# A change to a kernel

A Trainium2 kernel in raw Bass. Each change is traced through the code before it is run; then its result is given, and at the end why.

## The inputs

From the reference program:

~~~python
D_MODEL = 1024
BATCH = 1
SEQ = 512
DEPTH = 1
N_HEADS_A = 8
HEAD_DIM_A = 64
N_IDX_HEADS = 16
IDX_DIM = 64
TOPK_MAX = 256
N_HEADS_B = 8
QK_NOPE_DIM = 64
QK_ROPE_DIM = 32
V_DIM_B = 64
Q_LORA = 384
KV_LORA = 256
D_MIX = N_HEADS_A * HEAD_DIM_A + N_HEADS_B * V_DIM_B
D_FF = 2816
ROPE_THETA = 10000.0
EPS = 1e-6
Q_BLOCK = 128
PROJ_SIZES = (
    N_HEADS_A * HEAD_DIM_A,
    HEAD_DIM_A,
    HEAD_DIM_A,
    N_IDX_HEADS * IDX_DIM,
    IDX_DIM,
    N_IDX_HEADS,
    Q_LORA,
    KV_LORA,
    QK_ROPE_DIM,
)
D_PROJ = sum(PROJ_SIZES)
CTX_LEN = 256
GRID_W = 64
D_CONV = 1024
CONV_W = 3
N_Q_HEADS = 8
N_KV_HEADS = 2
HEAD_DIM = 128
GROUP = N_Q_HEADS // N_KV_HEADS
N_MOD = 9
Q_W = N_Q_HEADS * HEAD_DIM
KV_W = N_KV_HEADS * HEAD_DIM
PIECE_WIDTHS = (D_CONV, D_CONV, D_CONV, Q_W, KV_W, KV_W, 2 * D_MODEL)
D_IN = int(sum(PIECE_WIDTHS))
SPLITS = tuple(int(s) for s in np.cumsum(PIECE_WIDTHS)[:-1])
_drawn_inputs = setup_inputs
def setup_inputs(seed=0):
    out = dict(first_inputs(seed))
    for name, value in second_inputs(seed + 1).items():
        if name != "x":
            out[name + "_2"] = value
    return out
def setup_inputs(seed=0):
    import zlib
    import numpy as np
    out = dict(_drawn_inputs(seed))
    spreads = {}
    factors = {'g_q_lat': 5.279,
     'g_kv_lat': 3.717,
     'ctx_2': 8.0,
     'c_ctx_2': 3.475,
     'b_mod_2': 2.702,
     'norm1_g_2': 3.57,
     'norm3_g_2': 3.589,
     'q_norm_g_2': 8.0,
     'k_norm_g_2': 8.0}
    for name, (base, spread) in spreads.items():
        noise = np.random.default_rng([zlib.crc32(name.encode()), seed]).standard_normal(out[name].shape)
        drawn = base * np.exp(spread * noise) if base else spread * noise
        out[name] = __import__('jax').numpy.asarray(drawn.astype(out[name].dtype))
    for name, factor in factors.items():
        out[name] = (out[name] * factor).astype(out[name].dtype)
    return out
~~~

## The kernel

This version passes the check below. Parts that the changes do not touch are left out, as marked.

~~~python
import concourse.bass as bass
from concourse import mybir
from contextlib import ExitStack
P = 128
F32 = mybir.dt.float32
F32R = mybir.dt.float32r
ACT = mybir.ActivationFunctionType
ALU = mybir.AluOpType
AX = mybir.AxisListType
ds = bass.ds
T, TC, D, DFF = 512, 256, 1024, 2816
KD = D // P
# ... lines 13 to 16 left out
NMOD = 9
# ... lines 18 to 28 left out
for _name, _n in (("g_ffn1", 8), ("g_mix", 8), ("g_ffn2", 8), ("g_final", 8), ("g_q_lat", 3), ("g_kv_lat", 2),
                  ("norm1", 8), ("norm2", 8), ("norm3", 8), ("final", 8), ("q_norm", 1), ("k_norm", 1),
                  ("b_mod", NMOD * KD), ("conv", 24), ("c", 8), ("c_ctx", 8)):
    VEC[_name] = (_at, _n)
    _at += _n
NVEC = _at
class Count:
    def __init__(self, sem):
        self.sem, self.n, self.turn = sem, 0, 0
    def inc(self, ins):
        self.n += 1
        return ins.then_inc(self.sem, 1)
    def settle(self, eng, ins):
        self.inc(ins)
        eng.wait_ge(self.sem, self.turn + self.n)
def build(nc, inp, out):
    ctx = ExitStack()
    with ctx:
        def sb(name, shape, dt=F32, st=ctx):
            return st.enter_context(nc.sbuf_tensor(name, shape, dt))
        def sem(name):
            return ctx.enter_context(nc.semaphore(name))
# ... lines 51 to 56 left out
        ident, ones = sb("ident", [P, P]), sb("ones", [P, P])
        vecs = sb("vecs", [P, NVEC])
# ... lines 59 to 61 left out
        RB = sb("RB", [P, T])
        CV2 = sb("CV2", [P, KD, 2])
        MOD = sb("MOD", [P, NMOD * KD, 2])
# ... lines 65 to 71 left out
        MW = [sb(f"MW{s}", [P, KD, P], F32, ff) for s in range(2)]
# ... lines 73 to 104 left out
        MH, ML = sb("MH", [P, KD, T], F32R, mix), sb("ML", [P, KD, T], F32R, mix)
        mix.close()
        QT = sb("QT", [P, HC, T], F32, a2)
        KT = sb("KT", [P, KVC, TK], F32, a2)
        V2 = sb("V2", [P, TK // P, KVC * P], F32, a2)
        PT2 = sb("PT2", [P, TK // P, 4, P], F32, a2)
        TX = sb("TX", [P, 2, T], F32, a2)
        PX = sb("PX", [P, P], F32, a2)
        a2.close()
        PS = ctx.enter_context(nc.psum_tensor("PS", [P, 8 * 512], F32))
        B = [PS[:, i * 512:(i + 1) * 512] for i in range(8)]
        G, U, CG, CU = (B[0], B[2]), (B[1], B[3]), (B[4], B[6]), (B[5], B[7])
        w_loaded = [sem(f"w_loaded{s}") for s in range(2)]
        w_hi, w_lo = sem("w_hi"), sem("w_lo")
        pe_done = sem("pe_done")
        psum_free = sem("psum_free")
        h_split = sem("h_split")
        gate_done = sem("gate_done")
# ... lines 123 to 128 stand in the diff
        rope_y, rope_mm, rope_out = sem("rope_y"), sem("rope_mm"), sem("rope_out")
        lat_out = sem("lat_out")
        a_loaded = sem("a_loaded")
        ix_mm, ix_relu, ix_acc = sem("ix_mm"), sem("ix_relu"), sem("ix_acc")
        v_zero, v_mm, v_out = sem("v_zero"), sem("v_mm"), sem("v_out")
        pj_mm, pj_y, pj_sw, pj_out = sem("pj_mm"), sem("pj_y"), sem("pj_sw"), sem("pj_out")
        at_s, at_m, at_e, at_r, at_t, at_c = (sem(f"at_{c}") for c in "smertc")
        at_v, at_h, at_o = sem("at_v"), sem("at_h"), sem("at_o")
        conv_s = sem("conv_s")
        y_split, y_part = sem("y_split"), sem("y_part")
        ga_done = sem("ga_done")
        hn_sq, hn_mm, hn_rms, hn_z, hn_sw, hn_out = (sem(f"hn_{c}") for c in ("sq", "mm", "rms", "z", "sw", "out"))
        b_loaded = sem("b_loaded")
        v2_mm, v2_out = sem("v2_mm"), sem("v2_out")
        at2_s, at2_m, at2_e, at2_r, at2_t, at2_c = (sem(f"at2_{c}") for c in "smertc")
        at2_v, at2_h, at2_o = sem("at2_v"), sem("at2_h"), sem("at2_o")
        mix_s = sem("mix_s")
        ctx_loaded, ctx_tp, ctx_out = sem("ctx_loaded"), sem("ctx_tp"), sem("ctx_out")
        act_s, dve_s, pool_s, c2_s = sem("act_s"), sem("dve_s"), sem("pool_s"), sem("c2_s")
        out_s = sem("out_s")
        def vec(name, k=0):
            return vecs[:, VEC[name][0] + k:VEC[name][0] + k + 1]
# ... lines 151 to 154 left out
        def plan_ffn():
            return [(plan(c), plan(KD // 2)) for c in CHUNKS]
        def loaded(b0, u, i=0):
            return i * 32 + 16 * sum(dmas[(b0 + u) % 2:b0 + u + 1:2])
        ffn1 = plan_ffn()
        w_in_b = [plan(1, 4 if j == 4 else 1 if j == 9 else 2) for j in range(10)][0]
        v_b, pj_b = plan(1), plan(2, 3)
        wo_b = plan(KD // 2)
        ffn2 = plan_ffn()
        ffn3 = plan_ffn()
        conv_b, bg_b, gc_b, ga_b = plan(KD), plan(KD // 2), plan(KD), plan(KD // 2)
        q_b, k_b, v2_b = plan(HC // 2), plan(1), plan(1)
        ba_b, wo2_b = plan(KD // 2), plan(KD // 2)
        ffn4 = plan_ffn()
        NB = len(dmas)
        NF = DFF // P
        G0 = {"ffn1": 0, "ffn2": NF, "ffn3": 2 * NF, "conv": 3 * NF, "gc": 3 * NF + KD, "ffn4": 3 * NF + 2 * KD}
# ... lines 172 to 177 stand in the diff
        HALVED = ((2, 0), (2, 1), (8, 0))
        block = ctx.enter_context(nc.Block())
        def stage(eng, b0, n, straight=False):
            lead = n if straight else 2 if b0 == 0 else 0
            for j in range(lead):
                yield b0 + j, j, (b0 + j) % 2, (loaded(b0, j + 1) if b0 + j + 1 < len(dmas) else None)
            if lead < n:
                with eng.Fori(0, (n - lead) // 2) as i:
                    for u in range(lead, lead + 2):
                        yield i * 2 + (b0 + u), i * 2 + u, (b0 + u) % 2, i * 32 + loaded(b0, u + 1)
        def after(b, n):
            return None if isinstance(b, int) and b + n < 1 else b + n
        def wait(eng, s, value):
            if value is not None:
                eng.wait_ge(s, value)
        norms = []
        class Norm:
# ... lines 195 to 204 left out
        def items_of(n):
            found = []
            for half, t in enumerate(W_IN_TILES[2 * n:2 * n + 2]):
# ... lines 208 to 215 left out
        COPIED = [[h for h, t in enumerate(W_IN_TILES[2 * n:2 * n + 2]) if t[0] != "lat"] for n in range(10)]
# ... lines 217 to 252 left out
        norm2 = Norm(x_src, KD, T, lambda k: vec("g_ffn2", k), n_dst,
                     ready=lambda k: (psum_free, wo_b + k // 2 + 1))
# ... lines 255 to 259 left out
        def modulated(which, src, tok, dst, ready):
            i, v = MODULATED[which][1] - 1, MODULATED[which][2]
            return Norm(src, KD, tok, lambda k: GS[:, which, k:k + 1], dst,
                        shift=lambda k: MOD[:, i * KD + k, v:v + 1], ready=ready)
# ... lines 264 to 272 left out
        def hn_of(b):
            return [i for i, h in enumerate(HN) if h[0] == b]
        def hn_waves(b):
            return [hn_of(b)[w:w + 2] for w in range(0, len(hn_of(b)), 2)]
        def hn_bank(i):
            b, other, half, tok = HN[i][:4]
            return (G, U)[half][(b + other) % 2][:, 0:tok]
        UNITS2 = [(g, q, e) for g in range(KVC) for q in range(NT) for e in range(4)]
        @block.sync
        def _(sp):
            sp.dma_start(XIN[:, :, :], inp["x"][0].rearrange("(t p) d -> p t d", p=P)).then_inc(x_loaded, 16)
            for dst, src in ((ident, "ident"), (vecs, "vecs")):
                sp.dma_start(dst[:, :], inp[src]).then_inc(c_loaded, 16)
            def weights(w, k0, kn, c0, n):
                return w[k0 * P:(k0 + kn) * P, :].rearrange("(k p) n -> p k n", p=P)[:, :, ds(c0, n)]
            def mods(b0, j, s, m0):
                if m0 is None:
                    return
# ... lines 291 to 297 stand in the diff
                for b, j, s, _ in stage(sp, b0, n):
                    wait(sp, w_lo, after(b, -1))
                    raw = RAW[s][:, :].rearrange("p (h k c) -> p h k c", h=2, k=KD)
                    sp.dma_start(raw[:, 0], weights(wg, 0, KD, j * P + cg, P)).then_inc(w_loaded[s], 16)
                    sp.dma_start(raw[:, 1], weights(wu, 0, KD, j * P + cu, P)).then_inc(w_loaded[s], 16)
                    mods(b0, j, s, m0)
            def pairs(b0, n, w, k0, kn, c0, straight=False, m0=None):
                for b, j, s, _ in stage(sp, b0, n, straight):
                    wait(sp, w_lo, after(b, -1))
                    raw = RAW[s][:, 0:kn * 2 * P].rearrange("p (k c) -> p k c", k=kn)
                    h = kn // 2
                    sp.dma_start(raw[:, 0:h], weights(w, k0, h, j * (2 * P) + c0, 2 * P)).then_inc(w_loaded[s], 16)
                    sp.dma_start(raw[:, h:kn], weights(w, k0 + h, kn - h, j * (2 * P) + c0, 2 * P))\
                        .then_inc(w_loaded[s], 16)
                    mods(b0, j, s, m0)
            def ffn(stages, wg, cg, wu, cu, wd, last=False, m0=None):
                k0 = 0
                for c, (kn, (bg, bd)) in enumerate(zip(CHUNKS, stages)):
                    gate_up(bg, kn, wg, cg + k0 * P, wu, cu + k0 * P, m0)
                    m1 = None if m0 is None else m0 + kn
                    pairs(bd, KD // 2, wd, k0, kn, 0, last and c == 2, m1)
                    m0 = None if m0 is None else m1 + KD // 2
                    k0 += kn
            ffn(ffn1, inp["w1_gate"][0], 0, inp["w1_up"][0], 0, inp["w1_down"][0], m0=M0["ffn1"])
            w_in, w_uq, w_ukv = inp["w_in"][0], inp["w_uq"][0], inp["w_ukv"][0]
            for n in range(10):
                b = w_in_b + n
                s = b % 2
                sp.wait_ge(w_lo, b - 1)
                raw = RAW[s][:, :].rearrange("p (h k c) -> p h k c", h=2, k=KD)
                for half, (name, j, c) in enumerate(W_IN_TILES[2 * n:2 * n + 2]):
                    for c0, width, at in (MISC if name == "misc" else ((c, P, 0),)):
                        sp.dma_start(raw[:, half, :, at:at + width],
# ... lines 331 to 336 stand in the diff
            s = v_b % 2
            sp.wait_ge(w_lo, v_b - 1)
            for k in range(2):
                sp.dma_start(RAW[s][:, k * 512:(k + 1) * 512].rearrange("p (h c) -> p h c", h=HB),
                             w_ukv[k * P:(k + 1) * P].rearrange("p (h c) -> p h c", h=HB)[:, :, 64:128])\
                    .then_inc(w_loaded[s], 16)
            for n in range(2):
                b = pj_b + n
                s = b % 2
                sp.wait_ge(w_lo, b - 1)
                sp.dma_start(RAW[s][:, 0:1152].rearrange("p (k c) -> p k c", k=3),
                             w_uq[:, n * 384:(n + 1) * 384].rearrange("(k p) n -> p k n", p=P)).then_inc(w_loaded[s], 16)
                for k in range(2):
                    sp.dma_start(RAW[s][:, 1152 + k * 256:1408 + k * 256].rearrange("p (h c) -> p h c", h=4),
                                 w_ukv[k * P:(k + 1) * P].rearrange("p (h c) -> p h c", h=HB)[:, 4 * n:4 * n + 4, 0:64])\
                        .then_inc(w_loaded[s], 16)
            pairs(wo_b, KD // 2, inp["w_out"][0], 0, KD, 0, m0=M0["wo"])
# ... lines 354 to 359 stand in the diff
            pairs(bg_b, KD // 2, w_in2, 0, KD, 0)
            gate_up(gc_b, KD, w_in2, 4608, inp["w_branch_conv_2"][0], 0)
            pairs(ga_b, KD // 2, w_in2, 0, KD, 4608 + D)
            sp.wait_ge(pe_done, ga_b)
            sp.dma_start(TX[:, :, :], inp["rope128"]).then_inc(b_loaded, 16)
            sp.dma_start(PX[:, :], inp["perms"][:, 0, :]).then_inc(b_loaded, 16)
            pairs(q_b, HC // 2, w_in2, 0, KD, 3072)
            pairs(k_b, 1, w_in2, 0, KD, 4096, True)
            pairs(v2_b, 1, w_in2, 0, KD, 4352, True)
            pairs(ba_b, KD // 2, inp["w_branch_attn_2"][0], 0, KD, 0)
            pairs(wo2_b, KD // 2, inp["w_out_2"][0], 0, KD, 0)
            ffn(ffn4, w2, 0, w2, DFF, inp["ffn2_w_out_2"][0], True)
            sp.wait_ge(tp_out, 32 * 2)
            sp.dma_start(out[0].rearrange("(t p) d -> p t d", p=P), XIN[:, :, :]).then_inc(out_s, 16)
            sp.wait_ge(out_s, 16)
        @block.tensor
        def _(pe):
            def transposes(src_of, no, first_waits):
# ... lines 378 to 381 left out
            def norm(m, banks_free):
                for k in range(m.n):
                    if k == 0:
                        wait(pe, psum_free, banks_free)
                    pe.wait_ge(norm_sq, m.base + k + 1)
                    pe.matmul(B[7][:, 0:m.tok], ones[:, :], SA[:, k % 2, 0:m.tok],
                              start=k == 0, stop=k == m.n - 1).then_inc(norm_mm, 1)
            def begin(b):
                pe.wait_ge(w_lo, b + 1)
                wait(pe, psum_free, after(b, -1))
            def tile(outs, wt, xs, kn, ready=None):
                for k in range(kn):
                    if ready is not None:
                        pe.wait_ge(ready[0], ready[1] + k + 1)
                    wh, wl = wt(k)
                    for o, (xh, xl) in zip(outs, xs):
                        pe.matmul(o, wh, xh(k), start=k == 0, stop=False)
                        pe.matmul(o, wh, xl(k), start=False, stop=False)
                    for o, (xh, xl) in zip(outs, xs):
                        last = pe.matmul(o, wl, xh(k), start=False, stop=k == kn - 1)
                return last
            def part(h, l, a, b):
                return (lambda k: h[:, k, a:b]), (lambda k: l[:, k, a:b])
            def mods(b0, j, s, m0):
# ... lines 406 to 415 stand in the diff
                    begin(b)
                    for half in range(2):
                        def wt(k):
                            c = (half * KD + k) * P
                            return WH[s][:, c:c + P], WL[s][:, c:c + P]
                        if half and xu:
# ... lines 422 to 430 stand in the diff
                    for half in range(2):
                        def wt(k):
# ... lines 433 to 441 stand in the diff
            XCS = XS + [part(NH, NL, T, T + TC)]
            HS = [part(HH, HL, 0, T)]
            HCS = HS + [part(HH, HL, T, T + TC)]
            def ffn(stages, m, h0, xs, hs, banks, last=False, m0=None):
                for c, (kn, (bg, bd)) in enumerate(zip(CHUNKS, stages)):
                    gate_up(bg, kn, xs, banks, (norm_lo, m.low) if c == 0 else None, m0)
                    m1 = None if m0 is None else m0 + kn
                    pairs(bd, KD // 2, hs, banks, kn, (h_split, h0), last and c == 2, m1)
                    m0 = None if m0 is None else m1 + KD // 2
                    h0 += kn
            pe.wait_ge(c_loaded, 32)
            pe.wait_ge(x_loaded, 16)
# ... lines 454 to 460 stand in the diff
                for i, (kind, half, _) in enumerate(ITEMS[n], ITEM0[n]):
                    y = COPY0[n] + COPIED[n].index(half)
                    src = SA[:, y % 2, 0:T]
                    pe.wait_ge(rope_y, y + 1)
                    if i >= 2:
                        pe.wait_ge(rope_out, i - 1)
                    o = B[4 + i % 2]
                    if kind in ("wi", "va"):
                        for t in range(NT):
                            last = pe.transpose(o[:, t * P:(t + 1) * P], src[:, t * P:(t + 1) * P], ident[:, :])
                    else:
                        if kind == "twice":
                            pe.matmul(B[6 + i % 2][:, :], PERM[:, 1, :], src, start=True, stop=True)
                        p = {"rope": 0, "twice": 2, "kr": 3}[kind]
                        last = pe.matmul(o[:, :], PERM[:, p, :], src, start=True, stop=True)
                    last.then_inc(rope_mm, 1)
            for n in range(10):
# ... lines 478 to 590 left out
            pairs(wo_b, KD // 2, XS, xb, KD, m0=M0["wo"])
            norm(norm2, ffn2[0][0])
            ffn(ffn2, norm2, H0["ffn2"], XS, HS, xb, m0=M0["ffn2"])
# ... lines 594 to 603 left out
            ffn(ffn3, norm_c1, H0["ffn3"], XCS, HCS, xcb)
# ... lines 605 to 607 left out
            gate_up(conv_b, KD, XS, xb, (norm_lo, norm_x2.low))
            pairs(bg_b, KD // 2, XS, xb, KD)
            gate_up(gc_b, KD, XS, xb, None, xu=[part(YH, YL, 0, T)], ready_u=(y_split, 0))
            pairs(ga_b, KD // 2, XS, xb, KD)
            def head_sums(b):
                for i in hn_of(b):
# ... lines 614 to 617 left out
                    pe.matmul(B[4 + i % 2][:, 0:tok], ones[:, :], SA[:, i % 2, 0:tok], start=True, stop=True)\
# ... lines 619 to 709 left out
            ffn(ffn4, norm_x3, H0["ffn4"], XS, HS, xb, True)
# ... lines 711 to 714 left out
        def _(act):
            def split(s, at, b):
                act.wait_ge(w_loaded[1 - s], at)
                wait(act, pe_done, after(b, 0))
                act.activation(WH[1 - s][:, :], RAW[1 - s][:, :], ACT.Copy).then_inc(w_hi, 1)
            def norm(m):
                for k in range(m.n):
                    act.wait_ge(*m.ready(k))
                    if k >= 2:
                        act.wait_ge(norm_mm, m.base + k - 1)
                    act.activation(SA[:, k % 2, 0:m.tok], m.src(k), ACT.Square).then_inc(norm_sq, 1)
                act.wait_ge(norm_mm, m.base + m.n)
                act.activation(RB[:, 0:m.tok], B[7][:, 0:m.tok], ACT.Sqrt, bias=eps[:, :],
                               scale=1.0 / (m.n * P)).then_inc(norm_rms, 1)
                if m.dst:
                    for k in range(m.n):
                        act.wait_ge(norm_x, m.base + k + 1)
                        act.activation(m.dst(k)[0], VA[:, k % 2, 0:m.tok], ACT.Copy).then_inc(norm_hi, 1)
            def mods(b0, j, s, m0):
                if m0 is None:
# ... lines 735 to 751 stand in the diff
                        split(s, at, b)
                    mods(b0, j, s, m0)
            def ffn(stages, tok, last=False, m0=None):
                for c, (kn, (bg, bd)) in enumerate(zip(CHUNKS, stages)):
                    gate_up(bg, kn, tok, m0)
                    m1 = None if m0 is None else m0 + kn
                    only_split(bd, KD // 2, last and c == 2, m1)
                    m0 = None if m0 is None else m1 + KD // 2
            act.wait_ge(w_loaded[0], loaded(0, 0))
            act.activation(WH[0][:, :], RAW[0][:, :], ACT.Copy).then_inc(w_hi, 1)
            act.wait_ge(c2_s, 2)
            act.wait_ge(c_loaded, 32)
            for v, name in enumerate(("c", "c_ctx")):
                last = act.activation(CV2[:, :, v], vecs[:, VEC[name][0]:VEC[name][0] + KD], ACT.Silu)
            last.then_inc(act_s, 1)
            norm(norm1)
            ffn(ffn1, T, m0=M0["ffn1"])
            norm(norm_mix)
            for n in range(10):
                b = w_in_b + n
                split(b % 2, loaded(b, 1), b)
                for i, half in enumerate(COPIED[n], COPY0[n]):
# ... lines 774 to 778 left out
                    act.activation(SA[:, i % 2, 0:T], (G, U)[half][b % 2][:, :], ACT.Copy).then_inc(rope_y, 1)
# ... lines 780 to 790 left out
            def project(n):
                b = pj_b + n
                split(b % 2, loaded(b, 1), b)
                for i in range(4):
# ... lines 795 to 797 left out
                    act.activation(SF[0:96, (i % 2) * T:(i % 2 + 1) * T], B[6][0:96, :], ACT.Copy).then_inc(pj_y, 1)
# ... lines 799 to 804 left out
            def turned(u):
# ... lines 806 to 810 left out
                act.activation(pt_of(u), B[2 + u % 2][:, 0:keys].rearrange("p (s q) -> p s q", q=P), ACT.Copy)\
                    .then_inc(at_c, 1)
            def heads(g):
# ... lines 814 to 816 left out
                act.activation(o, i, ACT.Copy).then_inc(at_h, 1)
# ... lines 818 to 827 left out
            only_split(wo_b, KD // 2, m0=M0["wo"])
            norm(norm2)
            ffn(ffn2, T, m0=M0["ffn2"])
# ... lines 831 to 836 left out
            gate_up(conv_b, KD, T, func=ACT.Copy)
            only_split(bg_b, KD // 2)
            gate_up(gc_b, KD, T, func=ACT.Sigmoid)
            for b, j, s, at in stage(act, ga_b, KD // 2):
                split(s, at, b)
                act.wait_ge(pe_done, b + 1)
                for half in range(2):
                    o = GA[:, ds(j * 2 + half, 1), :].rearrange("p a t -> p (a t)")
# ... lines 845 to 867 left out
            def turned2(u):
                n = u // 4
                for x in range(2):
# ... lines 871 to 873 left out
                    act.activation(PT2[:, 3 * x:3 * x + 3, u % 4, :],
                                   B[4 + (2 * u + x) % 3][:, 0:3 * P].rearrange("p (t q) -> p t q", q=P),
                                   ACT.Copy).then_inc(at2_c, 1)
            def heads2(n):
                act.wait_ge(at2_v, n + 1)
                g, q = n // NT, n % NT
                act.activation(NH[:, g * 4:g * 4 + 4, q * P:(q + 1) * P],
                               B[7][:, :].rearrange("p (h q) -> p h q", h=4), ACT.Copy).then_inc(at2_h, 1)
# ... lines 882 to 895 left out
        def _(dve):
            own = Count(dve_s)
# ... lines 898 to 901 left out
            def norm(m):
                dve.wait_ge(norm_rms, m.no + 1)
                own.settle(dve, dve.reciprocal(RB[:, 0:m.tok], RB[:, 0:m.tok]))
                def low(k):
                    dve.wait_ge(norm_hi, m.low + k + 1)
                    h, l = m.dst(k)
                    dve.tensor_tensor(l, VA[:, k % 2, 0:m.tok], h.bitcast(F32), ALU.subtract).then_inc(norm_lo, 1)
                for k in range(m.n):
                    if m.dst and k >= 2:
                        dve.wait_ge(norm_lo, m.low + k - 1)
                    o = VA[:, k % 2, 0:m.tok] if m.dst else m.src(k)
                    ins = dve.scalar_tensor_tensor(out=o, in0=m.src(k), scalar=m.gain(k), in1=RB[:, 0:m.tok],
                                                   op0=ALU.mult, op1=ALU.mult)
                    if m.shift:
                        own.settle(dve, ins)
                        ins = dve.tensor_scalar(o, o, m.shift(k), None, ALU.add)
                    ins.then_inc(norm_x, 1)
                    if m.dst and k:
# ... lines 920 to 937 stand in the diff
                        if tok > T:
                            o = CX[:, ds(j * 2 + half, 1), :].rearrange("p a t -> p (a t)")
                            dve.scalar_tensor_tensor(out=o, in0=(CG, CU)[half][s][:, 0:tok - T],
                                                     scalar=by_ctx(j * 2 + half), in1=o, op0=ALU.mult, op1=ALU.add)
                        o = X[:, ds(j * 2 + half, 1), :].rearrange("p a t -> p (a t)")
                        last = dve.scalar_tensor_tensor(out=o, in0=bank[s][:, :], scalar=by(j * 2 + half), in1=o,
# ... lines 944 to 953 stand in the diff
                    dve.wait_ge(tp_done, no * 32 + t + 1)
                    dve.tensor_copy(dst_of(t), B[t % 4][:, 0:P]).then_inc(tp_out, 1)
            dve.memset(ones[:, :], 1.0).then_inc(c2_s, 1)
            dve.wait_ge(c2_s, 1)
            dve.memset(eps[:, :], EPS).then_inc(c2_s, 1)
            dve.wait_ge(c_loaded, 32)
            dve.wait_ge(w_hi, 1)
# ... lines 961 to 966 stand in the diff
            own.settle(dve, dve.memset(VAP[:, :, :, :], 0.0))
            for n in range(10):
                b = w_in_b + n
                s = b % 2
                split(s, b)
                dve.wait_ge(pe_done, b + 1)
                for i, half in enumerate(COPIED[n], COPY0[n]):
                    dve.wait_ge(rope_y, i + 1)
                for kind, half, _ in ITEMS[n]:
                    y = (G, U)[half][s]
                    if kind == "rope":
                        own.settle(dve, dve.tensor_tensor(VA[:, half, 0:T], y[:, :], TA[:, 0, :], ALU.mult))
                    if kind == "kr":
                        own.settle(dve, dve.tensor_tensor(KPE[64:96, :], y[64:96, :], TB[64:96, 0, :], ALU.mult))
                for half, t in enumerate(W_IN_TILES[2 * n:2 * n + 2]):
                    if t[0] == "lat":
                        own.settle(dve, dve.tensor_copy(CQ[:, t[1], :], (G, U)[half][s][:, :]))
                        dve.sem_inc(lat_out, 1)
                dve.sem_inc(psum_free, 1)
                for i, (kind, half, dst) in enumerate(ITEMS[n], ITEM0[n]):
# ... lines 987 to 990 left out
                    if kind == "wi":
                        ins = dve.tensor_scalar(WI[:, :, :], turned[:, :, 96:96 + IDX_HEADS],
                                                float(IDX_HEADS * 64) ** -0.5, None, ALU.mult)
# ... lines 994 to 996 left out
                    else:
                        r, tab = (slice(64, 96), TB) if kind == "kr" else (slice(0, P), TA)
                        if kind == "twice":
                            own.settle(dve, dve.tensor_tensor(VA[:, half, 0:T], B[6 + i % 2][:, :], TA[:, 0, :], ALU.mult))
                        own.settle(dve, dve.tensor_tensor(RB[r, :], o[r, :], tab[r, 1, :], ALU.mult))
                        a, d = (KPE[r, :], KPE[r, :]) if kind == "kr" else (VA[r, half, 0:T], dst)
                        ins = dve.tensor_tensor(d, a, RB[r, :], ALU.add)
# ... lines 1004 to 1008 left out
            for q in range(1, NT):
                keys = (q + 1) * P
                acc = BIAS[:, q - 1, 0:keys]
                for h in range(IDX_HEADS):
# ... lines 1013 to 1015 left out
                    dve.scalar_tensor_tensor(out=acc, in0=SA[:, n % 2, 0:keys], scalar=WI[:, q, h:h + 1],
                                             in1=acc if h else CM[:, (NT - 1 - q) * P:T],
                                             op0=ALU.mult, op1=ALU.add).then_inc(ix_acc, 1)
                    n += 1
            def select():
                for q in range(1, NT):
                    acc = BIAS[:, q - 1, 0:(q + 1) * P]
                    for r in range(TOPK // 8):
                        own.settle(dve, dve.max(M8[:, :], acc))
                        own.settle(dve, dve.match_replace(acc, M8[:, :], acc, 3 * NEG * 1e7))
                        yield
                    own.settle(dve, dve.tensor_scalar(acc, acc, 2 * NEG * 1e7, NEG, ALU.is_gt, ALU.mult))
# ... lines 1028 to 1038 left out
            for i in range(4):
                own.settle(dve, dve.tensor_copy(KB[64:96, i, :], KPE[64:96, :]))
            def project(n):
                b = pj_b + n
                split(b % 2, b)
                for i in range(4):
                    dve.wait_ge(pj_mm, 4 * n + i + 1)
                    dve.wait_ge(pj_y, 4 * n + i + 1)
                    own.settle(dve, dve.tensor_tensor(RB[0:96, :], B[6][0:96, :], TB[0:96, 0, :], ALU.mult))
                    dve.tensor_copy(KB[0:64, i, :], B[7][0:64, :])
                    dve.wait_ge(pj_sw, 4 * n + i + 1)
                    own.settle(dve, dve.tensor_tensor(QB[0:96, i, :], B[4][0:96, :], TB[0:96, 1, :], ALU.mult))
                    dve.tensor_tensor(QB[0:96, i, :], QB[0:96, i, :], RB[0:96, :], ALU.add).then_inc(pj_out, 1)
                    dve.wait_ge(pj_out, 4 * n + i + 1)
                dve.sem_inc(psum_free, 1)
            def masked(u):
# ... lines 1055 to 1062 left out
                own.settle(dve, dve.tensor_tensor_reduce(out=p_slot(u)[:, 0:keys], in0=B[u % 2][:, 0:keys], in1=bias,
                                                         scale=scale, scalar=3 * NEG * 1e7, op0=ALU.add, op1=ALU.max,
                                                         accum_out=nm))
                dve.tensor_scalar(nm, nm, -1.0, None, ALU.mult).then_inc(at_m, 1)
            def normalised(u):
# ... lines 1068 to 1070 left out
                own.settle(dve, dve.reciprocal(d, d))
                p = p_slot(u)[:, 0:keys]
                dve.tensor_scalar(p, p, d, None, ALU.mult).then_inc(at_r, 1)
            def heads(g):
                dve.wait_ge(at_h, g + 1)
                i = B[4][:, :] if g < 4 else B[4][:, :].rearrange("p (h q) -> p h q", h=4)
                dve.tensor_tensor(heads_out(g, NL), i, heads_out(g, NH).bitcast(F32), ALU.subtract).then_inc(at_o, 1)
            selection = select()
            for u in range(-AHEAD, len(UNITS)):
                if u >= 0:
                    normalised(u)
                if u + AHEAD in (0, 16):
                    project((u + AHEAD) // 16)
                if u + AHEAD == 32:
                    for _ in selection:
                        pass
                if u + AHEAD < len(UNITS):
                    masked(u + AHEAD)
                if u >= 0:
                    if u % PER_GROUP == 1 and u > 1:
                        heads(u // PER_GROUP - 1)
                    if u < 32:
                        next(selection, None)
# ... lines 1094 to 1106 stand in the diff
                                                 op1=ALU.mult))
            for n, (i, v) in enumerate(HALVED):
                own.settle(dve, dve.tensor_scalar(HG[:, n, :], MOD[:, i * KD:(i + 1) * KD, v], 0.5, None, ALU.mult))
            norm(norm_final)
            for t in range(2 * KD):
                dve.wait_ge(ctx_tp, t + 1)
                dve.tensor_copy(CX[:, t % KD, (t // KD) * P:(t // KD + 1) * P], B[t % 4][:, 0:P]).then_inc(ctx_out, 1)
            dve.wait_ge(norm_x, norm_final.base + KD)
            norm(norm_x1)
            norm(norm_c1)
            ffn(ffn3, T + TC, "ffn3", lambda t: HG[:, 0, ds(t, 1)], lambda t: HG[:, 1, ds(t, 1)])
            norm(norm_x2)
            norm(norm_c2)
            dve.wait_ge(norm_lo, norm_c2.low + KD)
            dve.memset(VA[:, :, 0:T + 2], 0.0).then_inc(conv_s, 1)
            for b, j, s, at in stage(dve, conv_b, KD):
                split(s, b)
                dve.wait_ge(gate_done, j + (G0["conv"] + 1))
                dve.wait_ge(conv_s, j * 3 + 1)
                dve.tensor_tensor(VA[:, s, 1:T + 1], SA[:, s, 0:T], U[s][:, :], ALU.mult).then_inc(psum_free, 1)
                dve.wait_ge(psum_free, b + 1)
                o = M[:, ds(j, 1), :].rearrange("p a t -> p (a t)")
                for tap in range(3):
                    w = vecs[:, ds(j + (VEC["conv"][0] + tap * KD), 1)]
                    src = VA[:, s, tap:tap + T]
                    if tap == 0:
                        dve.tensor_scalar(o, src, w, None, ALU.mult).then_inc(conv_s, 1)
                    else:
                        dve.wait_ge(conv_s, j * 3 + (tap + 1))
                        dve.scalar_tensor_tensor(out=o, in0=src, scalar=w, in1=o, op0=ALU.mult, op1=ALU.add)\
                            .then_inc(conv_s, 1)
            dve.wait_ge(conv_s, 3 * KD + 1)
            for b, j, s, at in stage(dve, bg_b, KD // 2, True):
# ... lines 1140 to 1143 left out
                for half in range(2):
                    last = dve.tensor_tensor(VA[:, half, 0:T], (G, U)[half][s][:, :], M[:, 2 * j + half, :], ALU.mult)
                last.then_inc(psum_free, 1)
            dve.wait_ge(psum_free, gc_b)
            for b, j, s, at in stage(dve, gc_b, KD):
                split(s, b)
                dve.wait_ge(gate_done, j + (G0["gc"] + 1))
                dve.wait_ge(pe_done, b + 1)
                dve.tensor_tensor(M[:, ds(j, 1), :].rearrange("p a t -> p (a t)"), SA[:, s, 0:T], U[s][:, :],
                                  ALU.mult).then_inc(psum_free, 1)
# ... lines 1154 to 1158 left out
            for b in range(q_b, k_b + 1):
                split(b % 2, b)
                for wave in hn_waves(b):
                    for i in wave:
                        tok = HN[i][3]
                        dve.wait_ge(hn_rms, i + 1)
                        own.settle(dve, dve.reciprocal(SA[:, i % 2, 0:tok], SA[:, i % 2, 0:tok]))
# ... lines 1166 to 1168 left out
                        dve.scalar_tensor_tensor(out=o, in0=hn_bank(i), scalar=vec(HN[i][4]), in1=SA[:, i % 2, 0:tok],
                                                 op0=ALU.mult, op1=ALU.mult).then_inc(hn_z, 1)
# ... lines 1171 to 1173 left out
                    for i in wave:
                        if HN[i][3] == T:
                            own.settle(dve, dve.tensor_tensor(RB[:, :], VA[:, i % 2, 0:T], TX[:, 0, :], ALU.mult))
                            dve.wait_ge(hn_sw, i + 1)
                            own.settle(dve, dve.tensor_tensor(HN[i][5], B[6 + i % 2], TX[:, 1, :], ALU.mult))
                            own.settle(dve, dve.tensor_tensor(HN[i][5], HN[i][5], RB[:, :], ALU.add))
# ... lines 1180 to 1186 left out
            def maximum2(u):
# ... lines 1188 to 1191 left out
                own.settle(dve, dve.tensor_reduce(nm, PS[:, (u % 2) * 1024:(u % 2) * 1024 + TK], AX.X, ALU.max,
                                                  negate=True))
                dve.tensor_scalar(nm, nm, float(P) ** -0.5, None, ALU.mult).then_inc(at2_m, 1)
            def normalised2(u):
                d = stat(DEN, u)
                dve.wait_ge(at2_e, u + 1)
                own.settle(dve, dve.reciprocal(d, d))
                p = p_slot2(u)
                dve.tensor_scalar(p, p, d, None, ALU.mult).then_inc(at2_r, 1)
# ... lines 1201 to 1214 left out
            for b, j, s, at in stage(dve, ba_b, KD // 2, True):
# ... lines 1216 to 1219 left out
                for half in range(2):
                    own.inc(dve.tensor_tensor(VA[:, half, 0:T], (G, U)[half][s][:, :], GA[:, 2 * j + half, :], ALU.mult))
                for half in range(2):
                    dve.wait_ge(dve_s, own.n)
                    last = dve.tensor_tensor(VA[:, half, 0:T], VA[:, half, 0:T], M[:, 2 * j + half, :], ALU.add)
                last.then_inc(psum_free, 1)
            down(wo2_b, T, lambda t: mod(5, t, 0), None)
            norm(norm_x3)
            ffn(ffn4, T, "ffn4", lambda t: HG[:, 2, ds(t, 1)], None, True)
# ... lines 1229 to 1231 left out
        def _(pool):
            def hidden(b0, n, tok, g0):
                for b, j, s, _ in stage(pool, b0, n):
                    pool.wait_ge(psum_free, b + 1)
                    h = HH[:, ds(j, 1), 0:tok].rearrange("p a t -> p (a t)")
                    l = HL[:, ds(j, 1), 0:tok].rearrange("p a t -> p (a t)")
                    pool.tensor_copy(h, VA[:, s, 0:tok]).then_inc(pool_s, 1)
                    pool.wait_ge(pool_s, j + (g0 + 1))
                    pool.tensor_tensor(l, VA[:, s, 0:tok], h.bitcast(F32), ALU.subtract).then_inc(h_split, 1)
            def ffn(stages, tok, g0):
                for kn, (bg, bd) in zip(CHUNKS, stages):
                    hidden(bg, kn, tok, g0)
                    g0 += kn
            def branch(b0, h_to, l_to, y0):
                for b, j, s, _ in stage(pool, b0, KD // 2, True):
# ... lines 1247 to 1256 left out
            ffn(ffn2, T, H0["ffn2"])
            ffn(ffn3, T + TC, H0["ffn3"])
            branch(bg_b, YH, YL, 0)
            branch(ba_b, MH, ML, KD)
            ffn(ffn4, T, H0["ffn4"])
# ... lines 1262 to 1304 left out
def kernel(**inputs):
# ... lines 1306 to 1310 left out
    given["vecs"] = _vectors(inputs)
# ... lines 1312 to 1320 left out
~~~

## The check

Each version is built for the chip and then run in the instruction-level simulator with its race detector on. The run must end, and the outputs must be finite and agree with the reference within bounds. A version can fail by a data race, a semaphore race, a deadlock, NaN or inf, wrong values, a read of memory that it has not written, or a refusal by the build. The simulator fills memory that was never written with NaN and refuses most reads of bytes that still belong to an earlier tile. The race detector takes semaphore waits and drains, with what follows from them, as order. Queue order serves between TensorE's matmuls and transposes, except in the row-tile case below; on another engine it does not order a compute instruction's write after an earlier compute instruction's read, whatever the distance. It also counts as data races, when nothing orders them, two engines on one PSUM bank and 32-partition quadrant, reads included; two matmuls from different row tiles of one tiling mode into one bank and quadrant; and two Pool instructions in which different Q7 cores both read or both write the same 16 partitions, the cores being counted from each operand's start partition. A wait on an engine's compute instruction covers its earlier compute instructions. Most reads of SBUF or PSUM bytes last written under another tensor's name are refused, padding included.

## Change 1, to the kernel above

~~~diff
--- before.py
+++ after.py
@@ -123,6 +123,7 @@
         norm_sq, norm_mm, norm_rms = sem("norm_sq"), sem("norm_mm"), sem("norm_rms")
         norm_x, norm_hi, norm_lo = sem("norm_x"), sem("norm_hi"), sem("norm_lo")
         mod_loaded = [sem(f"mod_loaded{s}") for s in range(2)]
+        mod_s = sem("mod_s")
         mod_done, mod_out = sem("mod_done"), sem("mod_out")
         x_loaded, c_loaded = sem("x_loaded"), sem("c_loaded")
         tp_done, tp_out = sem("tp_done"), sem("tp_out")
@@ -172,6 +173,10 @@
         H0 = {"ffn1": 0, "ffn2": NF, "ffn3": 2 * NF, "ffn4": 3 * NF}
         M0 = {"ffn1": 0, "wo": NF + 12, "ffn2": NF + 12 + KD // 2}
         assert M0["ffn2"] + NF + 12 == NMOD * KD
+        NCTX = 5 * KD
+        MACC = RB[:, :].rearrange("p (t v c) -> p t v c", t=2, v=2)
+        def vectors(m0):
+            return 2 if m0 < NCTX else 1
         def mod(i, k, v):
             return MOD[:, ds(k + i * KD, 1), v:v + 1].rearrange("p a b -> p (a b)")
         MODULATED = (("norm1", 1, 0), ("norm1", 1, 1), ("norm2", 4, 0), ("norm2", 4, 1), ("norm3", 7, 0))
@@ -291,7 +296,8 @@
                 t = (s + b0) % 2
                 if m0 == M0["wo"]:
                     sp.wait_ge(at_o, NG)
-                wait(sp, mod_done, after(j + m0, -1))
+                if not (isinstance(j, int) and j + m0 < 2):
+                    sp.wait_ge(mod_s, j * KD + KD * (m0 - 1))
                 sp.dma_start(MW[t][:, :, :], weights(inp["w_mod_2"][0], 0, KD, j * P + m0 * P, P))\
                     .then_inc(mod_loaded[t], 16)
             def gate_up(b0, n, wg, cg, wu, cu, m0=None):
@@ -331,6 +337,7 @@
                                      w_in[:, c0:c0 + width].rearrange("(k p) n -> p k n", p=P)).then_inc(w_loaded[s], 16)
                 if n == 0:
                     sp.wait_ge(pe_done, w_in_b)
+                    sp.wait_ge(mod_s, KD * M0["wo"])
                     for dst, src in ((TA, "rope64"), (TB, "rope96"), (PERM, "perms")):
                         sp.dma_start(dst[:, :, :], inp[src]).then_inc(a_loaded, 16)
                     sp.dma_start(CM[:, :], inp["causal"]).then_inc(a_loaded, 16)
@@ -354,6 +361,7 @@
             ffn(ffn2, inp["w2_gate"][0], 0, inp["w2_up"][0], 0, inp["w2_down"][0], m0=M0["ffn2"])
             w1, w2, w_in2 = inp["ffn1_w_in_2"][0], inp["ffn2_w_in_2"][0], inp["w_in_2"][0]
             sp.wait_ge(pe_done, ffn3[0][0])
+            sp.wait_ge(mod_s, KD * NMOD * KD)
             sp.dma_start(XIN[:, 0:2, :], inp["ctx_2"][0].rearrange("(t p) d -> p t d", p=P)).then_inc(ctx_loaded, 16)
             ffn(ffn3, w1, 0, w1, DFF, inp["ffn1_w_out_2"][0])
             gate_up(conv_b, KD, w_in2, D, w_in2, 2 * D)
@@ -406,10 +414,10 @@
                 if m0 is None:
                     return
                 t = (s + b0) % 2
-                pe.wait_ge(mod_loaded[t], j * 8 + (8 * (m0 - t) + 16))
+                pe.wait_ge(mod_s, j * KD + KD * (m0 + 1))
                 wait(pe, mod_out, after(j + m0, -1))
-                for k in range(KD):
-                    last = pe.matmul(B[4 + t][:, 0:2], MW[t][:, k, :], CV2[:, k, :], start=k == 0, stop=k == KD - 1)
+                for v in range(vectors(m0)):
+                    last = pe.matmul(B[4 + t][:, v:v + 1], MACC[:, t, v, :], ones[:, 0:1], start=True, stop=True)
                 last.then_inc(mod_done, 1)
             def gate_up(b0, n, xs, banks, ready, m0=None, xu=None, ready_u=None):
                 for b, j, s, _ in stage(pe, b0, n):
@@ -422,9 +430,8 @@
                             last = tile(banks[half][s], wt, xu, KD, ready_u)
                         else:
                             last = tile(banks[half][s], wt, xs, KD, ready)
-                        if half == 0:
-                            mods(b0, j, s, m0)
                     last.then_inc(pe_done, 1)
+                    mods(b0, j, s, m0)
             def pairs(b0, n, xs, banks, kn, ready=None, straight=False, m0=None):
                 for b, j, s, _ in stage(pe, b0, n, straight):
                     begin(b)
@@ -433,9 +440,8 @@
                             c = (k * 2 + half) * P
                             return WH[s][:, c:c + P], WL[s][:, c:c + P]
                         last = tile(banks[half][s], wt, xs, kn, ready)
-                        if half == 0:
-                            mods(b0, j, s, m0)
                     last.then_inc(pe_done, 1)
+                    mods(b0, j, s, m0)
             xb = [[[G[s][:, :]] for s in range(2)], [[U[s][:, :]] for s in range(2)]]
             xcb = [[[G[s][:, :], CG[s][:, 0:TC]] for s in range(2)], [[U[s][:, :], CU[s][:, 0:TC]] for s in range(2)]]
             XS = [part(NH, NL, 0, T)]
@@ -454,7 +460,6 @@
             pe.wait_ge(c2_s, 2)
             transposes(lambda t: XIN[:, t // KD, (t % KD) * P:(t % KD + 1) * P], 0, None)
             norm(norm1, None)
-            pe.wait_ge(act_s, 1)
             ffn(ffn1, norm1, H0["ffn1"], XS, HS, xb, m0=M0["ffn1"])
             norm(norm_mix, w_in_b)
             def items(n):
@@ -735,17 +740,18 @@
                     return
                 t = (s + b0) % 2
                 act.wait_ge(mod_done, j + (m0 + 1))
-                act.activation(MOD[:, ds(j + m0, 1), :].rearrange("p a b -> p (a b)"), B[4 + t][:, 0:2], ACT.Copy)\
+                nv = vectors(m0)
+                act.activation(MOD[:, ds(j + m0, 1), 0:nv].rearrange("p a b -> p (a b)"), B[4 + t][:, 0:nv], ACT.Copy)\
                     .then_inc(mod_out, 1)
             def gate_up(b0, n, tok, m0=None, func=ACT.Silu):
                 for b, j, s, at in stage(act, b0, n):
                     split(s, at, b)
-                    mods(b0, j, s, m0)
                     act.wait_ge(pe_done, b + 1)
                     wait(act, psum_free, after(b, -1))
                     if tok > T:
                         act.activation(SA[:, s, T:tok], CG[s][:, 0:tok - T], func)
                     act.activation(SA[:, s, 0:T], G[s][:, :], func).then_inc(gate_done, 1)
+                    mods(b0, j, s, m0)
             def only_split(b0, n, straight=False, m0=None):
                 for b, j, s, at in stage(act, b0, n, straight):
                     if at is not None:
@@ -920,18 +926,37 @@
                         low(k - 1)
                 if m.dst:
                     low(m.n - 1)
-            def gate_up(b0, n, tok, g0, h0):
+            def mods(b0, j, s, m0):
+                if m0 is None:
+                    return
+                t = (s + b0) % 2
+                dve.wait_ge(mod_loaded[t], j * 8 + (8 * (m0 - t) + 16))
+                wait(dve, mod_done, after(j + m0, -1))
+                for k in range(KD):
+                    if k:
+                        dve.wait_ge(mod_s, j * KD + (KD * m0 + k))
+                    for v in range(vectors(m0)):
+                        o = MACC[:, t, v, :]
+                        if k:
+                            last = dve.scalar_tensor_tensor(out=o, in0=MW[t][:, k, :], scalar=CV2[:, k, v:v + 1],
+                                                            in1=o, op0=ALU.mult, op1=ALU.add)
+                        else:
+                            last = dve.tensor_scalar(o, MW[t][:, k, :], CV2[:, k, v:v + 1], None, ALU.mult)
+                    last.then_inc(mod_s, 1)
+            def gate_up(b0, n, tok, g0, h0, m0=None):
                 for b, j, s, at in stage(dve, b0, n):
                     split(s, b)
+                    mods(b0, j, s, m0)
                     dve.wait_ge(gate_done, j + (g0 + 1))
                     wait(dve, h_split, after(j + h0, -1))
                     if tok > T:
                         dve.tensor_tensor(VA[:, s, T:tok], SA[:, s, T:tok], CU[s][:, 0:tok - T], ALU.mult)
                     dve.tensor_tensor(VA[:, s, 0:T], SA[:, s, 0:T], U[s][:, :], ALU.mult).then_inc(psum_free, 1)
-            def down(b0, tok, by, by_ctx, straight=False):
+            def down(b0, tok, by, by_ctx, straight=False, m0=None):
                 for b, j, s, at in stage(dve, b0, KD // 2, straight):
                     if at is not None:
                         split(s, b)
+                    mods(b0, j, s, m0)
                     dve.wait_ge(pe_done, b + 1)
                     dve.wait_ge(psum_free, b)
                     for half, bank in enumerate((G, U)):
@@ -944,10 +969,12 @@
                                                         op0=ALU.mult, op1=ALU.add)
                     last.then_inc(psum_free, 1)
             def ffn(stages, tok, name, by, by_ctx=None, last=False):
-                g0, h0 = G0[name], H0[name]
+                g0, h0, m0 = G0[name], H0[name], M0.get(name)
                 for c, (kn, (bg, bd)) in enumerate(zip(CHUNKS, stages)):
-                    gate_up(bg, kn, tok, g0, h0)
-                    down(bd, tok, by, by_ctx, last and c == 2)
+                    gate_up(bg, kn, tok, g0, h0, m0)
+                    m1 = None if m0 is None else m0 + kn
+                    down(bd, tok, by, by_ctx, last and c == 2, m1)
+                    m0 = None if m0 is None else m1 + KD // 2
                     g0, h0 = g0 + kn, h0 + kn
             def transposed(no, dst_of):
                 for t in range(32):
@@ -961,6 +988,7 @@
             dve.tensor_tensor(WL[0][:, :], RAW[0][:, :], WH[0][:, :].bitcast(F32), ALU.subtract).then_inc(w_lo, 1)
             transposed(0, lambda t: X[:, t % KD, (t // KD) * P:(t // KD + 1) * P])
             norm(norm1)
+            dve.wait_ge(act_s, 1)
             ffn(ffn1, T, "ffn1", lambda t: 0.5)
             norm(norm_mix)
             dve.wait_ge(a_loaded, 64)
@@ -1094,13 +1122,13 @@
                         if u % 2:
                             next(selection, None)
             heads(NG - 1)
-            down(wo_b, T, lambda t: 1.0, None)
+            down(wo_b, T, lambda t: 1.0, None, m0=M0["wo"])
             norm(norm2)
             ffn(ffn2, T, "ffn2", lambda t: 0.5)
             dve.wait_ge(mod_out, NMOD * KD)
             c = VEC["b_mod"][0]
-            for v in range(2):
-                own.settle(dve, dve.tensor_tensor(MOD[:, :, v], MOD[:, :, v], vecs[:, c:c + NMOD * KD], ALU.add))
+            for v, n in enumerate((NMOD * KD, NCTX)):
+                own.settle(dve, dve.tensor_tensor(MOD[:, 0:n, v], MOD[:, 0:n, v], vecs[:, c:c + n], ALU.add))
             for n, (name, i, v) in enumerate(MODULATED):
                 own.inc(dve.scalar_tensor_tensor(out=GS[:, n, :], in0=MOD[:, i * KD:(i + 1) * KD, v], scalar=1.0,
                                                  in1=vecs[:, VEC[name][0]:VEC[name][0] + KD], op0=ALU.add,
~~~

### Trace

1. The hunks, in order.
   - Semaphore `mod_s` is added.
   - `NCTX` = 40, `MACC` (a view of `RB`) and `vectors` are added.
   - SP `mods` waits on `mod_s` before it loads `MW[t]`.
   - SP waits `mod_s` before the TA/TB/PERM loads, and again before the `ctx_2` load.
   - PE `mods` replaces eight matmuls over `MW` and `CV2` with one or two over `MACC` and `ones[:, 0:1]`, and moves behind `pe_done`.
   - PE loses `wait_ge(act_s, 1)`.
   - ACT `mods` copies `nv` columns. In `gate_up` it moves behind `gate_done`.
   - DVE gains `mods`, called in `gate_up` and `down` after `split`, and the `act_s` wait.
   - The bias add on vector 1 covers 40 columns.

2. Shapes. `RB` is [128, 512] F32, and t=2, v=2, c=128 gives 512. The stationary operand `MACC[:, t, v, :]` is [128, 128], the moving one is [128, 1], and the output `B[4+t][:, v:v+1]` is [128, 1]. All are F32, as in the norm's `ones` matmul. The DVE operands are in SBUF and start at partition 0, and `CV2[:, k, v:v+1]` is a [P, 1] scalar.

3. Arithmetic. `MW[p, k, c]` is w[k*128+p, c]. DVE sums `MW[:, k, :] * CV2[:, k, v]` over k, and the ones matmul sums over partitions, which is the old product. The matmul for v=1 has `start=True` in the bank that holds column 0. The Trainium skill's PSUM page says that such a matmul clears written-bits and not data. Nothing accumulates afterwards, so column 0 stays.

4. Does `vectors(m0)` leave out a needed context column, since it takes the stage's m0 and not the tile's? ffn1 covers tiles 0..33, as 22 + 12 = 34, with two vectors. wo has m0=34 and covers 34..37 with two. ffn2's first gate stage has m0=38, still below 40, so all its tiles get two, 38 and 39 included. Later stages start past 40. Vector 1 is read at i=1, its shift at 0, i=4, its shift at 3, and i=2 through `HALVED`. The highest column is 39. The bias add for v=1 takes 0:40. No unwritten column is read.

5. Slots. t = (s+b0)%2 = j%2, and every m0 is even for even stage lengths, so tile m uses t=m%2. DVE waits `mod_loaded[t]` for `j*8 + 8*(m0-t) + 16`: m=0 gives 16, m=1 gives 16 on the other semaphore, m=2 gives 32. In a stage with m0=38: m=38 gives 320 = 16*20, the 20th even tile. These agree.

6. Reuse of `MW[t]`. SP waits mod_s >= 8*(m-1). m=2 waits for 8, which is tile 0 complete. m=36 waits for 280, which is tiles 0..34. The int case skips m=0 and m=1, which have no earlier user. DVE's k=7 increment covers both vectors' reads.

7. DVE chain. At tile m, step k waits mod_s >= 8m+k. Tile 0, k=1 waits for 1, and k=7 for 7. Tile 71, k=7 waits for 575, and the last increment gives 576 = `KD * NMOD * KD`. Where there are two vectors, the v=0 instruction has no increment, but v=1 follows it and the check counts earlier instructions as covered. So each read of `o` follows its write. Only DVE increments `mod_s`, and each target is met by one increment.

8. Reuse of `MACC[t]`. DVE waits mod_done >= m-1, so PE has read tile m-2. PE waits mod_s >= 8(m+1), which is the full accumulation. PE then waits mod_out >= m-1, so ACT has read bank 4+t of tile m-2. ACT reads after mod_done >= m+1. At any time the PE write and the ACT read stand in different banks or are ordered.

9. `RB` is also the norm's buffer. Can DVE's first tile overwrite `RB` while norm1's last `scalar_tensor_tensor` reads it? Queue order would not close that. The instruction increments `norm_x`, ACT waits for it and raises `norm_hi`, and `low(7)` waits for that `norm_hi` before DVE goes on. norm2 before ffn2 is the same. Before wo, the last printed reads of `RB` are in `project`, whose add is followed by `dve.wait_ge(pj_out, ...)`.

10. The other direction: ACT's Sqrt writes `RB` for norm_mix, norm2 or norm_final. ACT's last `mods` in each preceding stage waits mod_done for the last tile (34, 38, 72), and PE's read follows DVE's writes. Both are ordered before Sqrt.

11. `MW` shares space with later tensors, and `pe_done` no longer covers its readers. SP waits 8*34 = 272 for TA/TB/PERM, and 576 for the context load. DVE's `VAP` memset comes after norm_mix, whose `norm_rms` wait follows ACT, which follows mod_done 34, which follows DVE's reads. ACT writes come after the same mod_done. Some Pool and allocation lines are left out, so their aliases cannot be checked.

12. `CV2`: ACT's second Silu raises `act_s`, and DVE waits for it before ffn1. PE no longer reads `CV2`, so the removed wait takes no needed order with it. `ones` is covered by PE's `c2_s` wait of 2.

13. Is there a cycle? In gate_up block b, DVE does split(b), mods(b), then waits for the gate. PE does tiles(b), `pe_done`, then waits for DVE mods(b). ACT does split(b), gate(b), then waits for PE mods(b). DVE mods(b) needs only the MW load and mod_done of tile m-2. SP issues `MW` for b before raw b+1, and its mod_s wait names tile m-2. DVE split(b) needs ACT split(b) and raw b+1, for which SP waits w_lo >= b, raised earlier by DVE. PE then begins b+1 with w_lo b+2, already given by split(b).

14. In `down` the order is split, mods, `pe_done`. ACT's split precedes its mods there, so w_hi comes before the mod_done wait. For wo, SP's `at_o` wait needs `heads(NG - 1)`, which DVE runs before `down`. The chain moves.

15. Banks at the phase borders. At wo, B[4] was read by attention on ACT and DVE. PE's first mod waits for DVE's tile 34, which is behind `heads(NG - 1)` and its `at_h` wait. After ffn1, PE's use of B[4] for items waits `rope_y`, raised by ACT after its last mod copy. After ffn2, CG in B[4] follows norm waits on ACT.

16. The riskiest new access is DVE's writing of `MACC` over `RB` just after a norm. The `norm_hi` wait inside `low(m.n - 1)` closes it. The residue is unseen aliasing of `MW` and register use by the new loop waits, with nothing printed against either. The forecast is a pass.

Verdict before the run: it passes the check (chance of passing: 87 in 100).

### Result

The version deadlocked.

~~~text
DeadlockException: Deadlock detected!
simulate(): machine quiescent with 6 timeline(s) still parked — deadlock:
  Core 0: DVE waits for ACT, ACT waits for SP, SP waits for DVE.
  The program has branches, so an instruction said to be still to come may never run.
  Core 0: DVE is stuck at I-15024 (TensorTensor, kernel.py:906): w_hi (Sem102) is 85 and must be >= 86. ACT I-10742 (Activation, kernel.py:724) adds 1 on each pass of its loop, and ACT is stuck in that loop at I-10759; 44 more instructions would add to it.
  Core 0: ACT is stuck at I-10759 (RegisterAlu, just before kernel.py:724): w_loaded1 (Sem101) is 1344 and must be >= 1376. SP I-873 (DMACopy, kernel.py:307) would add 16, but comes 5 instructions after I-858, where SP is stuck; 41 more instructions would add to it.
  Core 0: SP is stuck at I-858 (DMACopy, kernel.py:365): mod_s (Sem116) is 568 and must be >= 576. DVE I-14968 (TensorScalarPtr, kernel.py:944) adds 1 on each pass of its loop, and DVE is stuck in that loop at I-15024; 15 more instructions would add to it.
  Core 0: PE is stuck at I-5255 (RegisterAlu, just before kernel.py:420): mod_s (Sem116) is 568 and must be >= 576. DVE I-14968 (TensorScalarPtr, kernel.py:944) adds 1 on each pass of its loop, and DVE is stuck in that loop at I-15024; 15 more instructions would add to it.
  Core 0: PL is stuck at I-18150 (FusedRegOps, just before kernel.py:1266): psum_free (Sem105) is 84 and must be >= 86. DVE I-15020 (TensorScalarPtr, kernel.py:968) adds 1 on each pass of its loop, and DVE is stuck in that loop at I-15024; 49 more instructions would add to it.
~~~

## Trying a fix

Blocks count to `ffn3[0][0]` = 85, so the last `down` block of ffn2 is 84 and carries tile 71. DVE stands in that block's `split`, wanting `w_hi` 86, ACT's split of raw 85. ACT wants `w_loaded1` 1376, up 32 from 1344: the two gate and up loads of block 85. SP issues those only after `sp.wait_ge(mod_s, KD * NMOD * KD)`, 576, and `mod_s` is 8*71 = 568. The last eight increments come from DVE's `mods`, placed behind that `split`. Step 13 saw the need for raw b+1 but not this wait. PE and Pool merely follow. Tile 71 must finish without raw 85. Calling `mods` before `split` in `down` gives that and keeps the wait. The 272 wait follows its raw load, so it is sound.

~~~diff
--- before.py
+++ after.py
@@ -955,7 +955,7 @@
             def down(b0, tok, by, by_ctx, straight=False, m0=None):
                 for b, j, s, at in stage(dve, b0, KD // 2, straight):
+                    mods(b0, j, s, m0)
                     if at is not None:
                         split(s, b)
-                    mods(b0, j, s, m0)
                     dve.wait_ge(pe_done, b + 1)
                     dve.wait_ge(psum_free, b)
~~~

Tile 71 now needs only its `MW` load, issued after raw 84, and `mod_done` 70, from block 82. So `mod_s` reaches 576, SP loads the context and raw 85, and both splits follow. PE's block 84 already has `w_lo` from the previous split. For wo, `heads(NG - 1)` still precedes the first accumulation. No count or allocation changes. Likely a pass; the remaining risk is a race in the code after ffn2, which the deadlock hid, or an alias in left-out lines. Chance of passing: 86 in 100.

The patched version passed the check.

The run confirms the cause: with `mods` ahead of `split` in `down`, the program ends and its outputs agree. It shows nothing of a chip, on which the patched version was not run. The patch cures the cycle and loosens no wait. The body of DVE's `split` is left out above; that it waits for `w_hi` is read from the message. In `down`, the split of the next weights now stands behind the tile's accumulation. `gate_up` keeps the old order, and the passing run shows no need to mend it.

## Why change 1 failed

A wait placed ahead of a prefetch must not need work that any engine does after waiting for that prefetch. Before the change, SP waited only for `pe_done` there. PE read `MW` before raising it and needed no weights of the next block for that.

A chip would hang too (not run): these are the program's own waits, and the Trainium skill's page on debugging hangs names unsatisfiable semaphore waits as a cause of hangs.

The trace in hindsight. Step 13 asked the right question, and what it says holds for the `gate_up` blocks that it names, but it tested only a block whose successor lies in the same stream of loads. It wrote that split(b) needs "raw b+1, for which SP waits w_lo >= b" and, with the `mod_s` wait for tile m-2 in SP's `mods`, named no other wait of SP before raw b+1. Before raw 85 there are two more, and one of them is the `mod_s` wait for 576.

Steps 7 and 11 had computed the 576 of the wait before the context load, but used it only for the count and for memory reuse. Neither asked what DVE must finish first.

Step 14 went wrong. It looked at `down`, noted "split, mods, `pe_done`", and ended with "The chain moves". Its claim that ACT's w_hi comes before the mod_done wait does not help at block 84, where ACT's split itself cannot start. The forecast of a pass in step 16 fell with it.

Setting the diff's wait, the following `ffn(ffn3, ...)` and DVE's order in `down` side by side shows the cycle.

To carry over. When a change adds a wait on an engine that issues prefetches, check whether the increments it needs come, on any engine, after a step that waits, directly or through other engines, for a load issued behind that wait. Borders between stages, where such a wait can stand ahead of the next block's weights, need this check as much as the blocks inside a stage.
